# A change to a kernel

A Trainium2 kernel in Tile. Each change is traced through the code before it is run; then its result is given, and at the end why.

## The inputs

From the reference program:

~~~python
D_MODEL = 1024
BATCH = 1
SEQ = 2048
DEPTH = 1
HEAD_DIM = 64
N_HEADS_A = 8
N_KV_A = 2
GROUP_A = N_HEADS_A // N_KV_A
WINDOW_A = 128
N_HEADS_B = 8
DILATED_PATTERNS = ((128, 1), (512, 4), (2048, 16))
WIDTH_A = N_HEADS_A * HEAD_DIM
WIDTH_B = N_HEADS_B * HEAD_DIM
D_MIX = WIDTH_A + WIDTH_B
KV_WIDTH_A = N_KV_A * HEAD_DIM
D_IN_PROJ = WIDTH_A + 2 * KV_WIDTH_A + 3 * WIDTH_B
N_BIAS_HEADS = N_HEADS_A + N_HEADS_B
NUM_BUCKETS = 32
MAX_DISTANCE = 1024
D_FF = 4 * D_MODEL
PLE_DIM = 256
EPS = 1e-6
NEG = -1e30
kernel_name = "hybrid_wingqa_dilated_sandwich_layer"
_drawn_inputs = setup_inputs
def setup_inputs(seed: int = 0) -> dict:
    key = jax.random.key(seed)
    ks = jax.random.split(key, 20)
    nrm = lambda k, shape, scale: (jax.random.normal(k, shape, jnp.float32) * scale)
    gain = lambda k, n: 1.0 + nrm(k, (DEPTH, n), 0.02)
    return {
        "x": nrm(ks[0], (BATCH, SEQ, D_MODEL), 1.0),
        "p": nrm(ks[1], (DEPTH, BATCH, SEQ, PLE_DIM), 1.0),
        "rel_bias_table": nrm(ks[2], (NUM_BUCKETS, N_BIAS_HEADS), 0.5),
        "g_pre_mix": gain(ks[3], D_MODEL),
        "w_in": nrm(ks[4], (DEPTH, D_MODEL, D_IN_PROJ), D_MODEL ** -0.5),
        "sink_a": nrm(ks[5], (DEPTH, N_HEADS_A), 0.5),
        "g_out_a": gain(ks[6], WIDTH_A),
        "g_out_b": gain(ks[7], WIDTH_B),
        "w_o": nrm(ks[8], (DEPTH, D_MIX, D_MODEL), D_MIX ** -0.5),
        "g_post_mix": gain(ks[9], D_MODEL),
        "g_pre_mlp": gain(ks[10], D_MODEL),
        "w_up": nrm(ks[11], (DEPTH, D_MODEL, D_FF), D_MODEL ** -0.5),
        "w_down": nrm(ks[12], (DEPTH, D_FF, D_MODEL), D_FF ** -0.5),
        "g_post_mlp": gain(ks[13], D_MODEL),
        "w_ple_proj": nrm(ks[14], (DEPTH, PLE_DIM, D_MODEL), PLE_DIM ** -0.5),
        "w_ple_gate": nrm(ks[15], (DEPTH, D_MODEL, D_MODEL), D_MODEL ** -0.5),
        "b_ple_gate": nrm(ks[16], (DEPTH, D_MODEL), 0.02),
        "g_post_ple": gain(ks[17], D_MODEL),
    }
def setup_inputs(seed=0):
    import zlib
    import numpy as np
    out = dict(_drawn_inputs(seed))
    spreads = {}
    factors = {'sink_a': 8.0,
     'g_out_a': 21.637,
     'g_out_b': 22.469,
     'g_post_mix': 11.269,
     'g_pre_mlp': 15.962,
     'g_post_mlp': 18.641,
     'b_ple_gate': 29.97,
     'g_post_ple': 25.605}
    for name, (base, spread) in spreads.items():
        noise = np.random.default_rng([zlib.crc32(name.encode()), seed]).standard_normal(out[name].shape)
        drawn = base * np.exp(spread * noise) if base else spread * noise
        out[name] = __import__('jax').numpy.asarray(drawn.astype(out[name].dtype))
    for name, factor in factors.items():
        out[name] = (out[name] * factor).astype(out[name].dtype)
    return out
~~~

## The kernel

This version passes the check below. Parts that the changes do not touch are left out, as marked.

~~~python
import itertools
import math
from contextlib import ExitStack
import numpy as np
import concourse.bacc as _bacc
import concourse.bass as bass
import concourse.tile as tile
from concourse import mybir
from concourse.bass_utils import run_bass_kernel_spmd
F32 = mybir.dt.float32
F32R = mybir.dt.float32r
AF = mybir.ActivationFunctionType
ALU = mybir.AluOpType
PSUM = bass.MemoryType.PSUM
DRAM = bass.MemoryType.DRAM
D = 1024
S = 2048
DH = 64
NH = 8
R = 16
NA = 128
DIN = 2304
DFF = 4096
PLE = 256
EPS = 1e-6
BIG = 1e30
NR = 512
NREP = 36
PATTERNS = (1, 4, 16)
VA0, VA1 = 640, 768
def _bucket(rel):
    half, max_exact = 16, 8
    n = np.abs(rel)
    nf = np.maximum(n, 1).astype(np.float32)
    large = max_exact + (
        np.log(nf / np.float32(max_exact)) / np.float32(math.log(1024 / max_exact))
        * np.float32(half - max_exact)
    ).astype(np.int32)
    large = np.minimum(large, half - 1)
    return np.where(rel > 0, half, 0) + np.where(n < max_exact, n, large)
def _constants():
    rel = np.arange(NR) - 255
    onehot = np.zeros((32, 4, NR), np.float32)
    mask = np.zeros((16, 4, NR), np.float32)
    for i, (dil, half) in enumerate(((1, 128), (1, 64), (4, 64), (16, 64))):
        b = _bucket(rel * dil)
        onehot[b, i, np.arange(NR)] = 1.0
        mask[:, i, :] = np.where(np.abs(rel) <= half, 0.0, BIG)[None]
    return onehot, mask, np.repeat(np.eye(32, dtype=np.float32), 64, axis=1)
def layer(ctx, tc, a, out):
    nc = tc.nc
    pe, act, dve, pool, sp = nc.tensor, nc.scalar, nc.vector, nc.gpsimd, nc.sync
# ... lines 53 to 61 left out
    def bcast(ap2, n):
        return bass.AP(tensor=ap2.tensor, offset=ap2.offset, ap=[[0, 128], [1, n]])
    dram = ctx.enter_context(tc.tile_pool(name="dram", bufs=1, space=DRAM))
    cst = ctx.enter_context(tc.tile_pool(name="cst", bufs=1, reuse_waits="tile"))
    sml = ctx.enter_context(tc.tile_pool(name="sml", bufs=6, reuse_waits="tile"))
    qkd = [dram.tile([128, S], F32, name=f"qkd{i}") for i in range(13)]
    vad = dram.tile([S, 128], F32, name="vad")
    vb3 = dram.tile([16, 128, 512], F32, name="vb3")
    vb1a = dram.tile([4, 128, 512], F32, name="vb1a")
    vb1o = dram.tile([15, 128, 512], F32, name="vb1o")
    vb2a = dram.tile([16, 128, 512], F32, name="vb2a")
    vb2o = dram.tile([12, 128, 512], F32, name="vb2o")
    oad = dram.tile([512, S], F32, name="oad")
    obd = [dram.tile([384, 512], F32, name=f"obd{i}") for i in range(4)]
    mad = dram.tile([S, D], F32, name="mad")
    hd = dram.tile([S, D], F32, name="hd")
    br = dram.tile([4, 8, NR], F32, name="br")
    skew = [dram.tile([8, NREP, NR], F32, name=f"sk{i}") for i in range(4)]
    vsp = dram.tile([2, 128, 8, 512], F32, name="vsp")
    pled = dram.tile([S, D], F32, name="pled")
    ident = cst.tile([128, 128], F32, name="ident")
    sp.dma_start(ident, a["ident"])
    nhalf = cst.tile([128, 1], F32, name="nhalf")
    pool.memset(nhalf, -0.5)
    ones = cst.tile([128, 1], F32, name="ones")
    pool.memset(ones, 1.0)
    gains = {}
    def load_gain(n, *srcs):
        gains[n] = cst.tile([128, 8], F32, name=n + "_t")
        w = 8 // len(srcs)
        for i, src in enumerate(srcs):
            sp.dma_start(gains[n][:, w * i : w * i + w], src.rearrange("o (k p) -> p (o k)", p=128))
    def row_ap(v, off, ap):
        return bass.AP(tensor=v.tensor, offset=v.offset + off, ap=ap)
    def rstd_of(ms):
        v = sml.tile([128, 1], F32, name="var", tag="var")
        dve.tensor_scalar_add(v, ms, EPS)
        r = sml.tile([128, 1], F32, name="rstd", tag="rstd")
        pool.tensor_tensor(r, v, nhalf, op=ALU.pow)
        return r
    def rms(src, junk):
        ms = sml.tile([128, 1], F32, name="ms", tag="ms")
        act.activation(junk, src, AF.Square, scale=1.0 / 32.0, accum_out=ms)
        return rstd_of(ms)
    def split(src, hi, lo):
        act.activation(hi, src, AF.Copy)
        dve.tensor_sub(lo, src, hi.bitcast(F32))
    def split_scaled(src, hi, lo, g):
        act.activation(hi, src, AF.Copy, scale=g)
        dve.scalar_tensor_tensor(lo, src, g, hi.bitcast(F32), op0=ALU.mult, op1=ALU.subtract)
    def mm3(ps, n, lh, ll, rh, rl):
        for k in range(n):
            pe.matmul(ps, lh(k), rh(k), start=k == 0, stop=False)
            pe.matmul(ps, lh(k), rl(k), start=False, stop=False)
            pe.matmul(ps, ll(k), rh(k), start=False, stop=k == n - 1)
    def transpose_tile(src, nk, hi, lo, pst, tag):
        for k0 in range(0, nk, 4):
            n = min(4, nk - k0)
            ps = pst.tile([128, 4, 128], F32, name=tag, tag=tag)
            for k in range(n):
                pe.transpose(ps[:, k, :], src[:, 128 * (k0 + k) : 128 * (k0 + k) + 128], ident)
            split(ps[:, 0:n, :], hi[:, k0 : k0 + n], lo[:, k0 : k0 + n])
    flip = [0, 2]
    def evac(dst, src):
        flip[0] = (flip[0] + 1) % flip[1]
        if flip[0] == 0:
            act.activation(dst, src, AF.Copy)
        else:
            dve.tensor_copy(dst, src)
    def run_items(items, lag2=2, lag3=3):
        for t in range(len(items) + lag3):
            for lag, stage_ in ((0, 0), (lag2, 1), (lag3, 2)):
                if 0 <= t - lag < len(items):
                    items[t - lag][stage_]()
    chunk_of = {}
    for c0 in list(range(0, 640, 128)) + list(range(768, 1792, 128)):
        chunk_of[c0] = len(chunk_of)
    load_gain("pre_mix", a["g_pre_mix"])
    def mm3_pieces(ps, n, lh, ll, rh, rl, per=2):
        for k in range(n):
            pe.matmul(ps, lh(k), rh(k), start=k == 0, stop=False)
            pe.matmul(ps, lh(k), rl(k), start=False, stop=False)
            pe.matmul(ps, ll(k), rh(k), start=False, stop=k == n - 1)
            if k % per == per - 1:
                yield
    def run(gen):
        for _ in gen:
            pass
    stage = ExitStack()
    ox = stage.enter_context(tc.tile_pool(name="ox", bufs=1, side="right", reuse_waits="tile"))
    sg = stage.enter_context(tc.tile_pool(name="sg", bufs=2, side="right", reuse_waits="tile"))
    raws = stage.enter_context(tc.tile_pool(name="raws", bufs=2, side="right", reuse_waits="tile"))
    wcp = stage.enter_context(tc.tile_pool(name="wcp", bufs=2, side="right", reuse_waits="tile"))
    u23 = ExitStack()
    up23 = u23.enter_context(tc.tile_pool(name="up23", bufs=1, side="right", reuse_waits="tile"))
    u01 = ExitStack()
    up01 = u01.enter_context(tc.tile_pool(name="up01", bufs=1, reuse_waits="tile"))
    u = []
    for tb in range(4):
        p_ = up01 if tb < 2 else up23
        u.append((p_.tile([128, 8, 512], F32R, name=f"uhi{tb}"), p_.tile([128, 8, 512], F32R, name=f"ulo{tb}")))
    def load_raw(c):
        raw = raws.tile([128, 8, 128], F32, name="wraw", tag="wraw")
        sp.dma_start(raw, w_in[:, :, c : c + 128])
        return raw
    def split_chunk(w, raw, ks):
        for k in ks:
            split_scaled(raw[:, k], w[:, 0, k], w[:, 1, k], gains["pre_mix"][:, k : k + 1])
    def load_chunk(pl, c):
        w = pl.tile([128, 2, 8, 128], F32R, name="wc", tag="wc")
        split_chunk(w, load_raw(c), range(8))
        return w
    def proj_chunk(w, c, tb, psm, pst, tag):
        uh, ul = u[tb]
        ps = psm.tile([128, 512], F32, name="psm", tag="psm")
        yield from mm3_pieces(ps, 8, lambda k: w[:, 0, k], lambda k: w[:, 1, k], lambda k: uh[:, k], lambda k: ul[:, k])
        t = sg.tile([128, 512], F32, name="sgt", tag="sgt")
        if c == VA0:
            evac(t, ps)
            pt = pst.tile([128, 4, 128], F32, name=tag, tag=tag)
            for j in range(4):
                pe.transpose(pt[:, j, :], t[:, 128 * j : 128 * j + 128], ident)
            t = sg.tile([128, 512], F32, name="sgt", tag="sgt")
            evac(t, pt.rearrange("p j n -> p (j n)"))
            act.dma_start(vad[512 * tb : 512 * tb + 512, :].rearrange("(j a) n -> a j n", j=4),
                         t.rearrange("a (j n) -> a j n", j=4))
            return
        if c < 512 or 768 <= c < 1280:
            act.activation(t, ps, AF.Copy, scale=-0.125)
        else:
            act.activation(t, ps, AF.Copy)
        act.dma_start(qkd[chunk_of[c]][:, 512 * tb : 512 * tb + 512], t)
    def store_v(t, r):
        b4, c4 = r // 4, r % 4
        row, chunk = 512, 128 * 512
        act.dma_start(vb3[r], t)
        act.dma_start(row_ap(vb1o, 8 * r * row, [[chunk, 15], [row, 8], [1, 512]]), t[4:124])
        for i, p0 in ((0, 0), (2, 112)):
            act.dma_start(row_ap(vb1a, i * chunk + 8 * r * row, [[chunk, 2], [row, 8], [1, 512]]), t[p0 : p0 + 16])
        act.dma_start(row_ap(vb2a, 4 * c4 * chunk + 32 * b4 * row, [[chunk, 4], [row, 32], [1, 512]]), t)
        act.dma_start(row_ap(vb2o, 3 * c4 * chunk + 32 * b4 * row, [[chunk, 3], [row, 32], [1, 512]]), t[16:112])
    def natural(dst, src, half, eng):
        eng(dst.rearrange("p (a r) -> p a r", r=R)[:, :, 8 * half : 8 * half + 8], src.rearrange("p (r a) -> p a r", r=8))
    def a_half(q, pair, half):
        raw = raws.tile([128, S // 2], F32, name="wraw", tag="wraw")
        sp.dma_start(raw, qkd[pair][:, half * S // 2 : (half + 1) * S // 2])
        return lambda: natural(q, raw, half, pool.tensor_copy)
    with ExitStack() as st:
        pst = st.enter_context(tc.tile_pool(name="pst", bufs=3, space=PSUM, reuse_waits="tile"))
        psm = st.enter_context(tc.tile_pool(name="psm", bufs=5, space=PSUM, reuse_waits="tile"))
        with ExitStack() as st1:
            w1 = st1.enter_context(tc.tile_pool(name="w1", bufs=2, side="right", reuse_waits="tile"))
            xp = st1.enter_context(tc.tile_pool(name="xp", bufs=3, side="right", reuse_waits="tile"))
            def prep_tile(tb, j):
                xt = xp.tile([128, D], F32, name="xt", tag="xt")
                sp.dma_start(xt, x_v[4 * tb + j])
                xn = xp.tile([128, D], F32, name="xn", tag="xn", bufs=2)
                r = rms(xt, xn)
                pool.tensor_scalar(xn, xt, r, 1.0, op0=ALU.mult, op1=ALU.mult)
                ts_ = slice(128 * j, 128 * j + 128)
                transpose_tile(xn, 8, u[tb][0][:, :, ts_], u[tb][1][:, :, ts_], pst, "pst")
# ... lines 223 to 235 left out
        with ExitStack() as st1:
            tp = st1.enter_context(tc.tile_pool(name="tp", bufs=1, side="right", reuse_waits="tile"))
            tab = tp.tile([32, 16], F32, name="tab")
            sp.dma_start(tab, a["rel_bias_table"])
            oh = tp.tile([32, 4, NR], F32, name="oh")
            sp.dma_start(oh, a["onehot"])
            mk = tp.tile([16, 4, NR], F32, name="mk")
            sp.dma_start(mk, a["mask"])
            for c in (256, 384):
                w = load_chunk(wcp, c)
                for tb in range(4):
                    run(proj_chunk(w, c, tb, psm, pst, "pst"))
                    if c == 256:
                        ps = pst.tile([16, NR], F32, name="bps", tag="pst")
# ... lines 250 to 254 left out
        with ExitStack() as st1:
            wvp = st1.enter_context(tc.tile_pool(name="wvp", bufs=1, side="right", reuse_waits="tile"))
            wv = wvp.tile([128, 2, 8, 512], F32R, name="wv")
            for k in range(8):
                if k % 2 == 0:
                    raw = raws.tile([128, 2, 512], F32, name="wraw", tag="wraw")
                    sp.dma_start(raw, w_in[:, k : k + 2, 1792:2304])
                split_scaled(raw[:, k % 2], wv[:, 0, k], wv[:, 1, k], gains["pre_mix"][:, k : k + 1])
            for r in range(16):
                uh, ul = u[r // 4]
                ts_ = slice(128 * (r % 4), 128 * (r % 4) + 128)
                ps = psm.tile([128, 512], F32, name="psm", tag="psm")
                mm3(ps, 8, lambda k: uh[:, k, ts_], lambda k: ul[:, k, ts_], lambda k: wv[:, 0, k], lambda k: wv[:, 1, k])
                t = sg.tile([128, 512], F32, name="sgt", tag="sgt")
                act.activation(t, ps, AF.Copy)
                store_v(t, r)
        att_a = ExitStack()
        qp = att_a.enter_context(tc.tile_pool(name="qp", bufs=2, side="right", reuse_waits="tile"))
        kp = att_a.enter_context(tc.tile_pool(name="kp", bufs=1, side="right", reuse_waits="tile"))
        kts = []
        for o in (0, 1):
            kt = kp.tile([128, S], F32, name=f"kt{o}")
            if o == 0:
                sp.dma_start(kt, qkd[4])
            else:
                sp.dma_start(kt[0:64], qkd[4][64:128])
                sp.dma_start(kt[64:128], qkd[4][0:64])
            kts.append(kt)
        q_next = qp.tile([128, S], F32, name="q", tag="q")
        for half in range(2):
            a_half(q_next, 0, half)()
        for c in [c for p in range(4) for c in (768 + 128 * p, 1280 + 128 * p)]:
# ... lines 287 to 289 left out
            for tb in range(2):
# ... lines 291 to 293 left out
    psm = att_ps.enter_context(tc.tile_pool(name="psm", bufs=2, space=PSUM, reuse_waits="tile"))
    ps_o = att_ps.enter_context(tc.tile_pool(name="ps_o", bufs=1, space=PSUM, reuse_waits="tile"))
    ps_t = att_ps.enter_context(tc.tile_pool(name="ps_t", bufs=2, space=PSUM, reuse_waits="tile"))
    ps_s = att_ps.enter_context(tc.tile_pool(name="ps_s", bufs=3, space=PSUM, reuse_waits="tile"))
    ordered = att_ps.enter_context(ExitStack())
    ordered.enter_context(tc.manual_schedule(engines=set(ORDERED)))
    HH = [slice(0, 64), slice(64, 128)]
    attb = ExitStack()
    bpre = attb.enter_context(tc.tile_pool(name="bpre", bufs=1, reuse_waits="tile"))
    vps = {2: bpre}
    kps = [bpre, None]
    def load_q(pair):
        q = bpre.tile([128, S], F32, name="bq", tag="bq")
        sp.dma_start(q, qkd[5 + pair])
        return q
    def load_k(pair):
        k = kps[pair % 2].tile([128, S], F32, name="bk", tag="bk")
        sp.dma_start(k, qkd[9 + pair])
        return k
    def load_v(pair, p):
        cols = slice(128 * pair, 128 * pair + 128)
        srcs = ((vb1a, vb1o), (vb2a, vb2o), (vb3,))[p]
        v = vps[p].tile([128, (19, 28, 16)[p], 128], F32, name=f"v{p}", tag=f"v{p}")
        n = 0
        for src in srcs:
            sp.dma_start(v[:, n : n + src.shape[0]], src[:, :, cols].rearrange("c p n -> p c n"))
            n += src.shape[0]
        return v
    def load_b3(pair):
        bs = []
        for hh in range(2):
            b = bpre.tile([128, 128], F32, name="b3", tag=f"b3{hh}")
            sp.dma_start(b, row_ap(skew[3], (2 * pair + hh) * NREP * NR + 255, [[NR - 8, 16], [NR - 1, 8], [1, 128]]))
            bs.append(b)
        return bs
    def load_text(i, h):
        text = raws.tile([128, 384], F32, name="text", tag="wraw")
        sp.dma_start(text, row_ap(skew[i], h * NREP * NR + 127, [[NR - 8, 16], [NR - 1, 8], [1, 384]]))
        return text
    clock, todo = [0], {}
    def later(dt, fn):
        todo.setdefault(clock[0] + dt, []).append(fn)
    def tick():
        while clock[0] in todo:
            for fn in todo.pop(clock[0]):
                fn()
        clock[0] += 1
    class Pipe:
        def __init__(self, between):
            self.items, self.t, self.between = [], 0, between
        def step(self):
            for stage_, lag in ((0, 0), (3, 3), (2, 2), (1, 0)):
                if 0 <= self.t - lag < len(self.items):
                    self.items[self.t - lag][stage_]()
            self.between(self.t)
            tick()
            self.t += 1
        def push(self, items):
            for item in items:
                self.items.append(item)
                self.step()
        def drain(self):
            for _ in range(3):
                self.step()
    st_b = {}
    with ExitStack() as st:
        ap2 = st.enter_context(tc.tile_pool(name="ap2", bufs=1, reuse_waits="tile"))
        ep = st.enter_context(tc.tile_pool(name="ep", bufs=4, reuse_waits="tile"))
        pp = st.enter_context(tc.tile_pool(name="pp", bufs=4, reuse_waits="tile"))
        bp = st.enter_context(tc.tile_pool(name="bp", bufs=2, reuse_waits="tile"))
        nsink = ap2.tile([128, 8], F32, name="nsink")
        sp.dma_start(nsink, bcast(a["sink_a"], 8))
        dve.tensor_scalar_mul(nsink, nsink, -1.0)
        va = ap2.tile([128, 16, 128], F32, name="va")
        def bias_a(b, h):
            text = load_text(0, h)
            return lambda: pool.tensor_copy(b.rearrange("p (k r a) -> p k r a", k=3, r=R),
                                            text.rearrange("p (k a r) -> p k r a", k=3, r=R))
        def new_bias():
            return [bp.tile([128, 384], F32, name="bt", tag=f"bt{hh}") for hh in range(2)]
# ... lines 374 to 376 left out
        def prefetch_a(pair):
            q, b = qp.tile([128, S], F32, name="q", tag="q"), new_bias()
            st_a["next"] = (q, b)
            starts = [lambda: a_half(q, pair, 0), lambda: a_half(q, pair, 1), lambda: bias_a(b[0], 2 * pair),
                      lambda: bias_a(b[1], 2 * pair + 1)]
            for i, start in enumerate(starts):
                later(2 * i, lambda start=start: later(2, start()))
        for kb in range(16):
            sp.dma_start(va[:, kb, :], row_ap(vad, 8 * kb * 128, [[128 * 128, 16], [128, 8], [1, 128]]))
        def normalise():
            e, dn, off = st_a["rd"].pop(0)
            rd = sml.tile([128, 2], F32, name="rd", tag="rd")
            dve.reciprocal(rd, dn)
            for hh in range(2):
                pool.tensor_scalar(e[:, hh, off:384], e[:, hh, off:384], rd[:, hh : hh + 1], 1.0,
                                   op0=ALU.mult, op1=ALU.mult)
        def a_item(pair, n):
# ... lines 394 to 400 left out
            def scores():
                if n == 0:
                    st_a["q"], st_a["b"] = st_a["next"]
                if n == 3 and pair < 3:
                    prefetch_a(pair + 1)
                box.update(q=st_a["q"], b=st_a["b"])
                ps = box["ps"] = [ps_s.tile([128, 512], F32, name="ps_s", tag="ps_s") for _ in range(2)]
                for hh in range(2):
                    kk = kts[(hh + g) % 2].rearrange("p (r a) -> p r a", r=R)[HH[hh], :, 8 * lo_b : 8 * hi_b + 8]
                    pe.matmul(ps[hh][:, 0:w], box["q"][HH[hh], 128 * n : 128 * n + 128],
                              kk.rearrange("p r (k a) -> p k r a", a=8), start=True, stop=True)
            def probs():
                if st_a["rd"]:
                    normalise()
                e = box["e"] = ep.tile([128, 2, 392], F32, name="e", tag="e")
                pool.tensor_copy(e[:, :, 384], nsink[:, 2 * pair : 2 * pair + 2])
                dn = sml.tile([128, 2], F32, name="dn", tag="dn")
                for hh in range(2):
                    tm = sml.tile([128, 1], F32, name="tm", tag="tm")
# ... lines 420 to 426 left out
            def turn():
                box["et"] = []
                for hh in range(2):
                    pt = ps_t.tile([128, 4, 128], F32, name="pt", tag="pt")
                    for kb in range(nb):
                        pe.transpose(pt[:, kb, :], box["e"][:, hh, off + 128 * kb : off + 128 * kb + 128], ident)
                    et = pp.tile([128, 3, 128], F32, name="et", tag="et")
                    if hh:
                        act.activation(et[:, 0:nb], pt[:, 0:nb], AF.Copy)
                    else:
                        dve.tensor_copy(et[:, 0:nb], pt[:, 0:nb])
                    box["et"].append(et)
            def values():
                if n % 4 == 0:
                    st_a["po"] = ps_o.tile([128, 512], F32, name="po", tag="po")
                if n == 0:
                    st_a["o"] = ap2.tile([128, S], F32, name="oc", tag="oc")
# ... lines 444 to 456 left out
        def rest_of_qk():
            cs = [c for p in range(4) for c in (768 + 128 * p, 1280 + 128 * p)]
            w = w_next
            for i, c in enumerate(cs):
                nxt = raw = None
                for n, tb in enumerate((2, 3)):
                    for m, _ in enumerate(proj_chunk(w, c, tb, psm, ps_t, "pt")):
                        if i < 7 and n == 0 and m == 0:
                            raw = load_raw(cs[i + 1])
                            nxt = wcp.tile([128, 2, 8, 128], F32R, name="wc", tag="wc")
                        if i < 7 and 4 * n + m >= 3:
                            j = 4 * n + m - 3
                            split_chunk(nxt, raw, range(2 * j, min(2 * j + 2, 8)))
                        yield
                w = nxt
# ... lines 472 to 474 left out
        def feed(t):
            if t == 57:
                st_b["q"] = load_q(0)
                st_b["k"] = {0: load_k(0)}
                st_b["v"] = {(0, 2): load_v(0, 2)}
                st_b["b"] = {(0, 2): load_b3(0)}
            next(fill, None)
# ... lines 482 to 490 left out
    def load_o(pl, opl, otag, pst, tag, src, t, last=None):
        o = opl.tile([128, 4, 128], F32, name="o", tag=otag)
        n = 4 if last is None else 3
        sp.dma_start(o[:, 0:n], src[:, 128 * t : 128 * t + 128].rearrange("(c p) s -> p c s", p=128))
        def halves():
            oh_ = pl.tile([128, 4, 128], F32R, name="oh_", tag="oh_")
            ol_ = pl.tile([128, 4, 128], F32R, name="ol_", tag="ol_")
            split(o[:, 0:n], oh_[:, 0:n], ol_[:, 0:n])
            act.activation(o[:, 0:n], o[:, 0:n], AF.Square)
            if last is not None:
                split(last, oh_[:, 3], ol_[:, 3])
                act.activation(o[:, 3], last, AF.Square)
            pool.tensor_tensor(o[:, 0:2], o[:, 0:2], o[:, 2:4], op=ALU.add)
            pool.tensor_tensor(o[:, 0], o[:, 0], o[:, 1], op=ALU.add)
            return oh_, ol_
        def norm():
            ps = pst.tile([128, 1], F32, name="pss", tag=tag)
            pe.matmul(ps, o[:, 0], ones, start=True, stop=True)
            ms = sml.tile([128, 1], F32, name="mso", tag="mso")
            dve.tensor_scalar(ms, ps, 1.0 / 512.0, EPS, op0=ALU.mult, op1=ALU.add)
            ro = sml.tile([128, 1], F32, name="ro", tag="ro")
            pool.tensor_tensor(ro, ms, nhalf, op=ALU.pow)
            return ro
        return halves, norm
    def load_wo_k(pl, tag, bufs, kk):
        raw = raws.tile([128, 1024], F32, name="wraw", tag="wraw")
        sp.dma_start(raw, w_o[:, kk, :])
        def halves():
            w = pl.tile([128, 2, 8, 128], F32R, name="wo", tag=tag, bufs=bufs).rearrange("p t k n -> p t (k n)")
            split_scaled(raw, w[:, 0], w[:, 1], gains["out"][:, kk : kk + 1])
            return w[:, 0], w[:, 1]
        return halves
    def load_wo(grp, to):
        def part(k):
            if k < 4:
                halves = load_wo_k(*((wcp, "wc", 2) if k < 2 else (wop, f"wo{k}", 1)), 4 * grp + k)
                later(2, lambda: (to.append(halves()), part(k + 1)))
        part(0)
    A1 = [0, 8, 112, 120] + [8 * c - 4 for c in range(1, 16)]
    wopx = ExitStack()
    wop = wopx.enter_context(tc.tile_pool(name="wop", bufs=2, side="right", reuse_waits="tile"))
    om = ox.tile([128, S], F32, name="om")
    with ExitStack() as st:
        bm = st.enter_context(tc.tile_pool(name="bm", bufs=1, reuse_waits="tile"))
        ep = st.enter_context(tc.tile_pool(name="ep", bufs=3, reuse_waits="tile"))
        pp = st.enter_context(tc.tile_pool(name="pp", bufs=2, reuse_waits="tile"))
        bp = st.enter_context(tc.tile_pool(name="bp", bufs=1, reuse_waits="tile"))
        xp = st.enter_context(tc.tile_pool(name="xp", bufs=1, side="right", reuse_waits="tile"))
        kps[1] = vps[0] = vps[1] = bm
        ops_ = bm.tile([128, 4, S], F32, name="ops")
        def op_of(pair, p):
            return (1, 2, 0 if pair % 2 == 0 else 3)[p]
        def load_bias(pair, i):
            bs = []
            def copies(text, b):
                for v in range(3):
                    src = text[:, 64 * v : 64 * v + 256]
                    if i == 1:
                        pool.tensor_copy(b[:, v].rearrange("p (k r a) -> p k r a", k=2, r=R),
                                         src.rearrange("p (k a r) -> p k r a", k=2, r=R))
                    else:
                        pool.tensor_copy(b[:, v].rearrange("p (k b a) -> p k b a", k=2, b=4),
                                         src.rearrange("p (k a b) -> p k b a", k=2, b=4))
            def part(hh):
                text, b = load_text(i, 2 * pair + hh), bs[hh]
                later(2, lambda: copies(text, b))
            for hh in range(2):
                bs.append(bp.tile([128, 3, 256], F32, name=f"b{i}", tag=f"b{i}{hh}"))
                later(hh, lambda hh=hh: part(hh))
            return bs
        def views(t, p):
            if p == 0:
                return t.rearrange("p (r a) -> p r a", r=R)
            return t.rearrange("p (b c a) -> p b c a", b=4, c=4)
        mixers = []
        sel = xp.tile([32, S], F32R, name="sel")
        def load_sel():
            def part(hf):
                raw = raws.tile([32, S // 2], F32, name="sraw", tag="wraw")
                sp.dma_start(raw, a["sel"][:, hf * S // 2 : (hf + 1) * S // 2])
                later(2, lambda: act.activation(sel[:, hf * S // 2 : (hf + 1) * S // 2], raw, AF.Copy))
            part(0)
            part(1)
        def b_item(pair, p, bank, half):
# ... lines 575 to 579 left out
            def place(j):
                q, qn, kk, v = box["q"], box["qn"], box["k"], box["vt"]
                if p == 0:
# ... lines 583 to 585 left out
                    return (qn[:, 128 * n : 128 * n + 128],
                            views(kk, 0)[:, :, a0 : a0 + 16].rearrange("p r (k a) -> p k r a", k=2), var,
                            [v[:, A1.index(a0 + 8 * c)] for c in range(2)])
                if p == 1:
                    c4, m = bank, j
                    var = 2 if m == 0 else (0 if m == 3 else 1)
                    a0 = 32 * m - 32 + 16 * var
                    return (qn[:, 512 * m + c4 : 512 * m + 512 : 4],
                            views(kk, 1)[:, :, c4, a0 : a0 + 64].rearrange("p b (k a) -> p k b a", k=2), var,
                            [v[:, 4 * c4 + a0 // 32 + c if a0 % 32 == 0 else 16 + 3 * c4 + a0 // 32 + c] for c in range(2)])
                r = 4 * bank + j
                rs = slice(128 * r, 128 * r + 128)
                return q[:, rs], kk[:, rs], None, [v[:, r]]
            def scores():
                if first_ and p == 2:
# ... lines 601 to 607 left out
                    st_b["tm"] = [bp.tile([128, 32], F32, name=f"tm{i}", tag=f"tm{i}", bufs=2) for i in range(3)]
                    st_b["dn"] = [bp.tile([128, 32], F32, name=f"dn{i}", tag=f"dn{i}", bufs=2) for i in range(3)]
                    st_b["qn"] = bm.tile([128, S], F32, name="qn", tag="qn")
# ... lines 611 to 615 left out
                ps = box["ps"] = [ps_s.tile([128, 512], F32, name="ps_s", tag="ps_s") for _ in range(2)]
# ... lines 617 to 622 left out
            def probs():
                e = box["e"] = ep.tile([128, 2, 512], F32, name="e", tag="e")
# ... lines 625 to 637 left out
            def turn():
                box["et"] = []
                for hh in range(2):
                    pt = ps_t.tile([128, 512], F32, name="pt", tag="pt")
# ... lines 642 to 646 left out
                    et = pp.tile([128, 512], F32, name="et", tag="et")
# ... lines 648 to 651 left out
            def values():
                if half == 0:
                    st_b["po"] = ps_o.tile([128, 512], F32, name="po", tag="po")
# ... lines 655 to 675 left out
        def mix(pair, tms, dns):
            sd = dram.tile([4, 32, 128], F32, name=f"sd{pair}")
            sv = xp.tile([32, 2, 3, 128], F32, name="sv", tag="sv")
            lo_ = min(op_of(pair, p) for p in range(3))
            s0, s2 = 1 - lo_, op_of(pair, 2) - lo_
            for kind, srcs in enumerate((tms, dns)):
                px = ps_t.tile([32, 3, 128], F32, name="px", tag="pt")
                for p in range(3):
                    pe.transpose(px[:, p, :], srcs[p], ident)
                tr = xp.tile([32, 2, 128], F32, name="tr", tag=f"tr{kind}")
# ... lines 686 to 698 left out
            mn = xp.tile([32, 128], F32, name="mn", tag="mn")
            dve.tensor_tensor(mn, sv[:, 0, 0, :], sv[:, 0, 1, :], op=ALU.min)
            dve.tensor_tensor(mn, mn, sv[:, 0, 2, :], op=ALU.min)
            wt = xp.tile([32, 3, 128], F32, name="wt", tag="wt")
# ... lines 703 to 707 left out
            z = xp.tile([32, 128], F32, name="z", tag="mn")
            dve.tensor_add(z, wd[:, 0, :], wd[:, 1, :])
            dve.tensor_add(z, z, wd[:, 2, :])
            rz = xp.tile([32, 128], F32, name="rz", tag="rz")
            dve.reciprocal(rz, z)
            dve.tensor_mul(wt, wt, rz.unsqueeze(1).to_broadcast([32, 3, 128]))
            ch = xp.tile([32, 3, 128], F32R, name="ch", tag="ch")
            cl = xp.tile([32, 3, 128], F32R, name="cl", tag="cl")
            act.activation(ch, wt, AF.Copy)
            yield
            dve.tensor_sub(cl, wt, ch.bitcast(F32))
            order = range(8) if pair < 3 else (4, 5, 6, 7, 0, 1, 2, 3)
            for n, rr in enumerate(order):
                for r in (2 * rr, 2 * rr + 1):
                    ps = ps_s.tile([128, 512], F32, name="cps", tag="ps_s")
# ... lines 723 to 736 left out
        def wo_first():
# ... lines 738 to 743 left out
            for t in range(16):
                ro = norm()
                for hf in range(2):
                    cs = slice(512 * hf, 512 * hf + 512)
                    ps = psm.tile([128, 512], F32, name="psm", tag="psm")
# ... lines 749 to 757 left out
                    mx = sg.tile([128, 512], F32, name="sgt", tag="sgt")
# ... lines 759 to 763 left out
        def ple():
            pw = [pl.tile([128, S], F32R, name="pw", tag=tag).rearrange("p (k n) -> p k n", k=2)
                  for pl, tag in ((bpre, "bk"), (bpre, "bq"))]
            raw = []
            for k in range(2):
                raw.append(raws.tile([128, 1024], F32, name="wraw", tag="wraw"))
# ... lines 770 to 773 left out
            def fetch(t):
                p_t = raws.tile([128, PLE], F32, name="p_t", tag="wraw")
                sp.dma_start(p_t, p_v[t])
                return p_t
            def prep(p_t):
                ph_ = wop.tile([128, 4, 128], F32R, name="oh_", tag="oh_")
                pl_ = wop.tile([128, 4, 128], F32R, name="ol_", tag="ol_")
                transpose_tile(p_t, 2, ph_, pl_, ps_t, "pt")
                return ph_, pl_
# ... lines 783 to 786 left out
            for t in range(16):
                ph_, pl_ = cur
                p0, p1 = p1, fetch(t + 2) if t < 14 else None
                for hf in range(2):
                    cs = slice(512 * hf, 512 * hf + 512)
                    ps = psm.tile([128, 512], F32, name="psm", tag="psm")
# ... lines 793 to 796 left out
                    mx = sg.tile([128, 512], F32, name="sgt", tag="sgt")
# ... lines 798 to 802 left out
        def advance():
            for m in list(mixers):
                if next(m, 0) == 0:
                    mixers.remove(m)
        def feed_b(t):
            advance()
            if 11 <= t < 84:
                if t % 12 != 5:
                    next(fill1, None)
            elif t >= 84:
                if t == 84:
                    run(fill1)
                    load_wo(1, st_b["wb"])
                if t >= 86:
                    next(fill2)
# ... lines 818 to 831 left out
    vtp = mlp.enter_context(tc.tile_pool(name="vtp", bufs=1, reuse_waits="tile"))
    def new_vt(i):
        return [vtp.tile([128, 8, 512], F32R, name=f"vt{i}{j}", tag=f"vt{i}{j}") for j in range(2)]
    vt = [new_vt(0), new_vt(1)]
    count = [0, 0]
    def f_weights(fc):
        i = count[0] % 2
        count[0] += 1
        uh = fu[i].tile([128, 8, 256], F32R, name="uph", tag=f"uph{i}")
        ul = fu[i].tile([128, 8, 256], F32R, name="upl", tag=f"upl{i}")
        for k4 in range(2):
            raw = fr.tile([128, 4, 256], F32, name="upraw", tag="wraw")
# ... lines 844 to 848 left out
        for f in range(2):
            i = count[1] % 3
            count[1] += 1
            raw = fr.tile([128, D], F32, name="dnraw", tag="wraw")
            sp.dma_start(raw, w_dn[:, 2 * fc + f, :])
            th = fd[i].tile([128, D], F32R, name="dnh", tag=f"dnh{i}")
            tl = fd[i].tile([128, D], F32R, name="dnl", tag=f"dnl{i}")
# ... lines 856 to 858 left out
    with ExitStack() as st:
        h2 = st.enter_context(tc.tile_pool(name="h2", bufs=3, reuse_waits="tile"))
        np_ = st.enter_context(tc.tile_pool(name="np_", bufs=3, reuse_waits="tile"))
        vs_ = st.enter_context(tc.tile_pool(name="vs_", bufs=2, reuse_waits="tile"))
        mp = st.enter_context(tc.tile_pool(name="mp", bufs=3, side="right", reuse_waits="tile"))
        gp = st.enter_context(tc.tile_pool(name="gp", bufs=1, side="right", reuse_waits="tile"))
        psm = itertools.cycle([st.enter_context(tc.tile_pool(name=f"psm{i}", bufs=1, space=PSUM, reuse_waits="tile"))
                               for i in range(5)])
        pst = st.enter_context(tc.tile_pool(name="pst", bufs=3, space=PSUM, reuse_waits="tile"))
        wb = st_b["wb"]
        gb = gp.tile([128, D], F32, name="gb")
        sp.dma_start(gb, bcast(a["g_post_mix"], D))
        def c_item(t):
            box = {}
            def s1():
                box["o"] = load_o(h2, h2, "o", pst, "pst", obd[t // 4], t % 4, om[:, 128 * t : 128 * t + 128])
                box["o"] = (*box["o"][0](), box["o"][1]())
                mx = mp.tile([128, D], F32, name="mx", tag="mx", bufs=4)
                sp.dma_start(mx, mad[128 * t : 128 * t + 128, :])
                xt = mp.tile([128, D], F32, name="xt", tag="xt")
                sp.dma_start(xt, x_v[t])
                box.update(mx=mx, xt=xt)
            def s2():
                oh_, ol_, ro = box["o"]
                mx, xt = box["mx"], box["xt"]
                for hf in range(2):
                    cs = slice(512 * hf, 512 * hf + 512)
                    ps = next(psm).tile([128, 512], F32, name="psm", tag="psm")
# ... lines 887 to 889 left out
                vn = np_.tile([128, D], F32, name="vn", tag="vn")
# ... lines 891 to 898 left out
            def s3():
# ... lines 900 to 906 left out
                vs = vs_.tile([128, 8, 128], F32, name="vs", tag="vs")
                for k0 in (0, 4):
                    ps = pst.tile([128, 4, 128], F32, name="pst", tag="pst")
# ... lines 910 to 918 left out
    with ExitStack() as st:
        stack = [st]
        def right(name, bufs=1):
            return (stack[-1]).enter_context(tc.tile_pool(name=name, bufs=bufs, side="right", reuse_waits="tile"))
# ... lines 923 to 928 left out
        psu = stack[1].enter_context(tc.tile_pool(name="psu", bufs=2, space=PSUM, reuse_waits="tile"))
        psd = stack[1].enter_context(tc.tile_pool(name="psd", bufs=4, space=PSUM, reuse_waits="tile"))
        gb = acp.tile([128, D], F32, name="gb")
        sp.dma_start(gb, bcast(a["g_post_mlp"], D))
        def post(half, accs, tiles=range(8)):
            for t in tiles:
                r16 = 8 * half + t
                acc = accs[t]
                h1 = fr.tile([128, D], F32, name="h1", tag="wraw")
                sp.dma_start(h1, hd[128 * r16 : 128 * r16 + 128, :])
                ms = sml.tile([128, 2], F32, name="ms2", tag="ms2")
                for hf in range(2):
                    junk = rp.tile([128, 512], F32, name="rl", tag="rl")
                    act.activation(junk, acc[:, 512 * hf : 512 * hf + 512], AF.Square, scale=1.0 / 32.0,
                                   accum_out=ms[:, hf : hf + 1])
                mt = sml.tile([128, 1], F32, name="mt", tag="mt")
# ... lines 945 to 950 left out
        for half in range(2):
            accs = None
            for fc in range(16):
# ... lines 954 to 956 left out
                ah = [ap_.tile([128, 1024], F32R, name="ah", tag="ah") for _ in range(2)]
                al = [ap_.tile([128, 1024], F32R, name="al", tag="al") for _ in range(2)]
                for i in range(2):
                    for f in range(2):
                        fs = slice(128 * f, 128 * f + 128)
                        ps = psu.tile([128, 512], F32, name="psu", tag=f"psu{i}")
                        mm3(ps, 8, lambda k: uh[:, k, fs], lambda k: ul[:, k, fs],
                            lambda k: vt[i][0][:, k, :], lambda k: vt[i][1][:, k, :])
                        rl = rp.tile([128, 512], F32, name="rl", tag="rl")
# ... lines 966 to 969 left out
                    if fc == 15:
                        vt[i] = new_vt(i)
                        for k in range(0, 8, 2):
                            raw = fr.tile([128, 2, 512], F32, name="vraw", tag="wraw")
# ... lines 974 to 979 left out
                if fc == 0:
                    accs = [acp.tile([128, D], F32, name=f"acc{t}", tag=f"acc{t}") for t in range(8)]
                for t in range(8):
                    tk = slice(128 * t, 128 * t + 128)
                    for hf in range(2):
                        cs = slice(512 * hf, 512 * hf + 512)
                        ps = psd.tile([128, 512], F32, name="psd", tag="psd")
# ... lines 987 to 994 left out
        hp = st.enter_context(tc.tile_pool(name="hp", bufs=2, reuse_waits="tile"))
        wp = st.enter_context(tc.tile_pool(name="wp", bufs=1, reuse_waits="tile"))
        pst = st.enter_context(tc.tile_pool(name="pst", bufs=3, space=PSUM, reuse_waits="tile"))
        psm = st.enter_context(tc.tile_pool(name="psm", bufs=5, space=PSUM, reuse_waits="tile"))
        gp = wp.tile([128, D], F32, name="gp")
        bb = wp.tile([128, D], F32, name="bb")
        def d_item(t):
            box = {}
            def s1():
                h = hp.tile([128, D], F32, name="h2", tag="h2", bufs=3)
                sp.dma_start(h, hd[128 * t : 128 * t + 128, :])
                pl = hp.tile([128, D], F32, name="pl", tag="pl", bufs=3)
                sp.dma_start(pl, pled[128 * t : 128 * t + 128, :])
                if t == 1:
                    sp.dma_start(bb, bcast(a["b_ple_gate"], D))
                    sp.dma_start(gp, bcast(a["g_post_ple"], D))
                box.update(h=h, pl=pl)
            def s2():
                hh_ = hp.tile([128, 8, 128], F32R, name="hh_", tag="hh_")
                hl_ = hp.tile([128, 8, 128], F32R, name="hl_", tag="hl_")
                transpose_tile(box["h"], 8, hh_, hl_, pst, "pst")
                box.update(hh=hh_, hl=hl_)
            def s3():
                y = hp.tile([128, D], F32, name="y", tag="y")
                if t == 15:
                    ms = sml.tile([128, 2], F32, name="ms2", tag="ms2")
                for hf in range(2):
                    cs = slice(512 * hf, 512 * hf + 512)
                    ps = psm.tile([128, 512], F32, name="psm", tag="psm")
# ... lines 1024 to 1036 left out
                else:
                    mt = sml.tile([128, 1], F32, name="mt", tag="mt")
# ... lines 1039 to 1043 left out
            def s0():
                if t < 8:
                    post(*pending, [t])
# ... lines 1047 to 1049 left out
NAMES = ("x", "p", "rel_bias_table", "g_pre_mix", "w_in", "sink_a", "g_out_a", "g_out_b", "w_o", "g_post_mix",
         "g_pre_mlp", "w_up", "w_down", "g_post_mlp", "w_ple_proj", "w_ple_gate", "b_ple_gate", "g_post_ple")
ORDERED = (mybir.EngineType.PE, mybir.EngineType.Activation, mybir.EngineType.DVE, mybir.EngineType.Pool, mybir.EngineType.SP)
def kernel(**inputs):
# ... lines 1054 to 1060 left out
    aps = {
        n: nc.dram_tensor(f"in_{n}_dram", v.shape, mybir.dt.from_np(v.dtype), kind="ExternalInput").ap()
        for n, v in arrays.items()
    }
    out = nc.dram_tensor("out_0_dram", (1, S, D), F32, kind="ExternalOutput").ap()
# ... lines 1066 to 1070 left out
~~~

## The check

Each version is built for the chip and then run in the instruction-level simulator with its race detector on. The run must end, and the outputs must be finite and agree with the reference within bounds. A version can fail by a data race, a semaphore race, a deadlock, NaN or inf, wrong values, a read of memory that it has not written, or a refusal by the build. The simulator fills memory that was never written with NaN and refuses most reads of bytes that still belong to an earlier tile. Tile gives a tile its slot at its first write; tiles of one tag take their slots in the order in which the code first writes them, while other ready work may be reordered; a deadlock over slots is found when the kernel is built.

## Change 1, to the kernel above

~~~diff
--- before.py
+++ after.py
@@ -69,8 +69,6 @@
     vb3 = dram.tile([16, 128, 512], F32, name="vb3")
     vb1a = dram.tile([4, 128, 512], F32, name="vb1a")
     vb1o = dram.tile([15, 128, 512], F32, name="vb1o")
-    vb2a = dram.tile([16, 128, 512], F32, name="vb2a")
-    vb2o = dram.tile([12, 128, 512], F32, name="vb2o")
     oad = dram.tile([512, S], F32, name="oad")
     obd = [dram.tile([384, 512], F32, name=f"obd{i}") for i in range(4)]
     mad = dram.tile([S, D], F32, name="mad")
@@ -191,15 +189,6 @@
         else:
             act.activation(t, ps, AF.Copy)
         act.dma_start(qkd[chunk_of[c]][:, 512 * tb : 512 * tb + 512], t)
-    def store_v(t, r):
-        b4, c4 = r // 4, r % 4
-        row, chunk = 512, 128 * 512
-        act.dma_start(vb3[r], t)
-        act.dma_start(row_ap(vb1o, 8 * r * row, [[chunk, 15], [row, 8], [1, 512]]), t[4:124])
-        for i, p0 in ((0, 0), (2, 112)):
-            act.dma_start(row_ap(vb1a, i * chunk + 8 * r * row, [[chunk, 2], [row, 8], [1, 512]]), t[p0 : p0 + 16])
-        act.dma_start(row_ap(vb2a, 4 * c4 * chunk + 32 * b4 * row, [[chunk, 4], [row, 32], [1, 512]]), t)
-        act.dma_start(row_ap(vb2o, 3 * c4 * chunk + 32 * b4 * row, [[chunk, 3], [row, 32], [1, 512]]), t[16:112])
     def natural(dst, src, half, eng):
         eng(dst.rearrange("p (a r) -> p a r", r=R)[:, :, 8 * half : 8 * half + 8], src.rearrange("p (r a) -> p a r", r=8))
     def a_half(q, pair, half):
@@ -267,26 +256,29 @@
                 mm3(ps, 8, lambda k: uh[:, k, ts_], lambda k: ul[:, k, ts_], lambda k: wv[:, 0, k], lambda k: wv[:, 1, k])
                 t = sg.tile([128, 512], F32, name="sgt", tag="sgt")
                 act.activation(t, ps, AF.Copy)
-                store_v(t, r)
+                act.dma_start(vb3[r], t)
         att_a = ExitStack()
         qp = att_a.enter_context(tc.tile_pool(name="qp", bufs=2, side="right", reuse_waits="tile"))
         kp = att_a.enter_context(tc.tile_pool(name="kp", bufs=1, side="right", reuse_waits="tile"))
         kts = []
-        for o in (0, 1):
-            kt = kp.tile([128, S], F32, name=f"kt{o}")
-            if o == 0:
-                sp.dma_start(kt, qkd[4])
-            else:
-                sp.dma_start(kt[0:64], qkd[4][64:128])
-                sp.dma_start(kt[64:128], qkd[4][0:64])
-            kts.append(kt)
-        q_next = qp.tile([128, S], F32, name="q", tag="q")
-        for half in range(2):
-            a_half(q_next, 0, half)()
+        def load_group_a():
+            for o in (0, 1):
+                kt = kp.tile([128, S], F32, name=f"kt{o}")
+                if o == 0:
+                    sp.dma_start(kt, qkd[4])
+                else:
+                    sp.dma_start(kt[0:64], qkd[4][64:128])
+                    sp.dma_start(kt[64:128], qkd[4][0:64])
+                kts.append(kt)
+            q_next = qp.tile([128, S], F32, name="q", tag="q")
+            for half in range(2):
+                a_half(q_next, 0, half)()
+            return q_next
         for c in [c for p in range(4) for c in (768 + 128 * p, 1280 + 128 * p)]:
             w = load_chunk(wcp, c)
             if c == 1664:
                 w_next = load_chunk(wcp, 768)
+                q_next = load_group_a()
             for tb in range(2):
                 run(proj_chunk(w, c, tb, psm, pst, "pst"))
     u01.close()
@@ -310,14 +302,28 @@
         k = kps[pair % 2].tile([128, S], F32, name="bk", tag="bk")
         sp.dma_start(k, qkd[9 + pair])
         return k
+    VROW, VCHUNK = 512, 128 * 512
+    def relay_v():
+        n = 8 * VROW
+        sp.dma_start(row_ap(vb1o, 0, [[n, 16], [VCHUNK, 15], [1, n]]), row_ap(vb3, 4 * VROW, [[VCHUNK, 16], [n, 15], [1, n]]))
+        for i, a0 in ((0, 0), (2, 112)):
+            sp.dma_start(row_ap(vb1a, i * VCHUNK, [[n, 16], [VCHUNK, 2], [1, n]]),
+                         row_ap(vb3, a0 * VROW, [[VCHUNK, 16], [n, 2], [1, n]]))
     def load_v(pair, p):
-        cols = slice(128 * pair, 128 * pair + 128)
-        srcs = ((vb1a, vb1o), (vb2a, vb2o), (vb3,))[p]
-        v = vps[p].tile([128, (19, 28, 16)[p], 128], F32, name=f"v{p}", tag=f"v{p}")
-        n = 0
-        for src in srcs:
-            sp.dma_start(v[:, n : n + src.shape[0]], src[:, :, cols].rearrange("c p n -> p c n"))
-            n += src.shape[0]
+        c0 = 128 * pair
+        cols = slice(c0, c0 + 128)
+        v = vps[p].tile([128, (19, 32, 16)[p], 128], F32, name=f"v{p}", tag=f"v{p}")
+        if p == 2:
+            sp.dma_start(v, vb3[:, :, cols].rearrange("c p n -> p c n"))
+        elif p == 0:
+            sp.dma_start(v[:, 0:4, :], vb1a[:, :, cols].rearrange("c p n -> p c n"))
+            sp.dma_start(v[:, 4:19, :], vb1o[:, :, cols].rearrange("c p n -> p c n"))
+        else:
+            for b4 in range(4):
+                for n, a0 in ((0, 0), (16, 16)):
+                    m = 15 if n and b4 == 3 else 16
+                    sp.dma_start(v[32 * b4 : 32 * b4 + 32, n : n + m, :],
+                                 row_ap(vb3, 4 * b4 * VCHUNK + a0 * VROW + c0, [[VROW, 32], [32 * VROW, m], [1, 128]]))
         return v
     def load_b3(pair):
         bs = []
@@ -381,8 +387,6 @@
                       lambda: bias_a(b[1], 2 * pair + 1)]
             for i, start in enumerate(starts):
                 later(2 * i, lambda start=start: later(2, start()))
-        for kb in range(16):
-            sp.dma_start(va[:, kb, :], row_ap(vad, 8 * kb * 128, [[128 * 128, 16], [128, 8], [1, 128]]))
         def normalise():
             e, dn, off = st_a["rd"].pop(0)
             rd = sml.tile([128, 2], F32, name="rd", tag="rd")
@@ -472,6 +476,9 @@
         fill = rest_of_qk()
         for _ in range(5):
             next(fill)
+        for kb in range(16):
+            sp.dma_start(va[:, kb, :], row_ap(vad, 8 * kb * 128, [[128 * 128, 16], [128, 8], [1, 128]]))
+        relay_v()
         def feed(t):
             if t == 57:
                 st_b["q"] = load_q(0)
@@ -592,7 +599,7 @@
                     a0 = 32 * m - 32 + 16 * var
                     return (qn[:, 512 * m + c4 : 512 * m + 512 : 4],
                             views(kk, 1)[:, :, c4, a0 : a0 + 64].rearrange("p b (k a) -> p k b a", k=2), var,
-                            [v[:, 4 * c4 + a0 // 32 + c if a0 % 32 == 0 else 16 + 3 * c4 + a0 // 32 + c] for c in range(2)])
+                            [v[:, 4 * c4 + a0 // 32 + c + (16 if a0 % 32 else 0)] for c in range(2)])
                 r = 4 * bank + j
                 rs = slice(128 * r, 128 * r + 128)
                 return q[:, rs], kk[:, rs], None, [v[:, r]]
~~~

### Trace

1. Hunks in order.
 (a) DRAM tiles `vb2a`, `vb2o` go.
 (b) `store_v` goes.
 (c) The V loop stores only `vb3[r]`. The `kt0`/`kt1`/`q` loads move into `load_group_a()`, called at `c == 1664`.
 (d) `relay_v` copies `vb3` to `vb1o`/`vb1a` on SP. `load_v` reads `vb3` directly for p == 1, and tag `v1` grows from 28 to 32 chunks.
 (e) The `va` loads move behind five steps of `fill`, and `relay_v()` follows them.
 (f) The index into `v` for p == 1 changes.

2. Does `relay_v` write the old bytes of `vb1o`? Old: chunk c, row 8r+j came from `t[4+8c+j]` of tile r. New destination: `[[n,16],[VCHUNK,15],[1,n]]`, n = 4096. For r=0, c=0 it is rows 0..7 of chunk 0, from source rows 4..11 of `vb3[0]`. For r=7, c=7 it is rows 56..63 of chunk 7, from rows 60..67. For r=15, c=14 it is rows 120..127 of chunk 14, from rows 116..123. All agree.

3. And `vb1a`? i=0 takes a0=0: chunks 0 and 1 get rows 0..7 and 8..15. i=2 takes a0=112: chunks 2 and 3 get rows 112..119 and 120..127. This is the old mapping, and all 4 x 128 rows are written. Each destination element is named once within a DMA, as the DMA page of the Trainium skill requires. The outer dim of 16 uses 16 engines, and each run is 16 KiB.

4. Who orders `relay_v` after the stores? The source is `vb3` under its own tile name, written by `act.dma_start(vb3[r], t)` for all 16 r before this point. Tile tracks that read after write, as it tracked `row_ap(vad, ...)` against the `vad` stores. `load_v(pair, 0)` then reads `vb1a`/`vb1o` after `relay_v` in program order on tracked tiles. Nothing here makes SP wait for something issued later.

5. Does `load_v` for p == 1 fetch the right rows? The source offset is `4*b4*VCHUNK + a0*VROW + c0`, with steps of 1 row (32) and 32 rows (m).
 - b4=0, n=0, k=0: rows 0..31 of r=0 go to partitions 0..31. The old `vb2a` chunk 0 is the same.
 - b4=2, k=6: 192 rows past r=8 is r=9, rows 64..95. Old: c4=1, m=2, chunk 6. Same.
 - b4=3, n=16, m=15, k=14: 448+16 rows past r=12 is r=15, rows 80..111. Legal.
 - b4=0, n=16, k=15: 496 rows past r=0 is r=3, row 112, running to row 15 of r=4. In bounds and written, though mixed.

6. Is chunk 31, unwritten in partitions 96..127, ever read? `place` gives a0 = 0, 16, 48, 64 for m = 0..3. Only 16 and 48 take `+16`, with a0//32 + c in 0..2. The largest index is 16 + 12 + 2 = 30. The spilled chunks 19, 23, 27 and 31 are never taken. Old `16 + 3*c4 + a0//32 + c` held rows 16+32(a0//32+c), as the new chunk does. Even a0 gives 0..15. The values hold.

7. Are the moved group-A loads safe? `kt` reads `qkd[4]`, chunk 512; its producer is in left-out lines 223 to 235 or just before, still earlier in the code. The printed loop from 768 on writes indices 5 and up. `a_half` takes `wraw` slots after the raws of chunks 1664 and 768, whose splits are already coded. `q_next` is returned and bound before use. No cycle is visible.

8. The `va` loads: `va` is read in `values`, partly left out, which runs from the later attention items. The loads still precede the definition of `feed`. The three relay DMAs sit behind them on SP.

9. Space: `v1` grows by 4 x 512 = 2048 bytes per partition in `bm`. Does phase B hold it? The pools open together, in bytes:
 - `ox` 8192; `sg` 4096; `raws` 8192; `wcp` 16384.
 - `wop`: `oh_`, `ol_` 2 x 2 x 2048 = 8192, plus `wo2`, `wo3` 16384; 24576.
 - Running 61440.
 - `bpre`: `bq` 8192, `bk` 8192, `v2` 8192, two `b3` 1024; 25600. Running 87040.
 - `bm`: `ops` 32768, `v0` 9728, `v1` 16384, `bk` 8192, `qn` 8192; 75264. Running 162304.
 - `ep` 3 x 4096 = 12288; `pp` 2 x 2048 = 4096. Running 178688.
 - `bp`: four biases of 3072 and twelve slots of 128; 13824. Running 192512.
 - `xp`: `sel` 8192, `sv` 3072, two `tr` 2048, `mn` 512, `wt` 1536, `rz` 512, `ch` and `cl` 3072; 18944. Running 211456.

10. The small pools: tiles are padded to 32 bytes per partition. `cst` has `ident` 512, `nhalf` and `ones` 64, and at least two gains of 32, so 640 or more. `sml` has bufs=6, so 192 per tag: `var`, `rstd`, `ms`, `rd`, `dn`, `tm`, `mso`, `ro` give 1536. The total is about 213632, more with `ms2` and `mt`.

11. Against the limit: the SBUF page of the Trainium skill gives 224 KiB less a 16 KiB descriptor scratch, about 208 KiB, which is 212992. The new sum is over by roughly 640 bytes. The old sum was 2048 less, about 211584, inside by about 1400. So the count agrees with a passing version before and crosses the limit after. The squeezed depths in this phase (`ep` 3, `pp` 2, `bp` 1, against 4, 4, 2 in phase A) point the same way.

12. What could undo this? The constructor in left-out lines 1054 to 1060 could shrink the scratch, and the closings of `u23` and `att_a` are unseen. They were taken as closed, which is the favourable reading. Without padding of the small tiles the sum would be near 212300 and fit.

13. Weighing: layout, indices, ordering and unwritten bytes all close. The one open fault is the 2 KiB growth of `v1` in a phase with about 1.4 KiB to spare by the printed tiles. It would be met first, while pools are being placed. The forecast is a refusal for lack of space, with real doubt because the exact limit in force is not printed; otherwise the version should pass.

Verdict before the run: the build refuses it (chance of passing: 46 in 100).

### Result

The version was refused by the build.

~~~text
ValueError: Not enough space for pool "xp" with 18.5 kb per partition, max_allocated=0 in MemoryType.SB. There was 17.3125 kb per partition left
  Pool allocated at kernel.py:545
  line 1073, in kernel: with tile.TileContext(nc, schedule_with_timeline_sim=True) as tc, ExitStack() as ctx:
~~~

## Trying a fix

Steps 9 to 11 found this fault. Pool `xp` needs 18.5 kb and 17.3125 kb are left, 1216 bytes short; `v1` grew by 2048. Dropping only chunk 31 returns 512 bytes, so all four unread chunks, 19, 23, 27 and 31, must go.

~~~diff
--- before.py
+++ after.py
@@ -313,5 +313,5 @@
         c0 = 128 * pair
         cols = slice(c0, c0 + 128)
-        v = vps[p].tile([128, (19, 32, 16)[p], 128], F32, name=f"v{p}", tag=f"v{p}")
+        v = vps[p].tile([128, (19, 28, 16)[p], 128], F32, name=f"v{p}", tag=f"v{p}")
         if p == 2:
             sp.dma_start(v, vb3[:, :, cols].rearrange("c p n -> p c n"))
@@ -321,8 +321,11 @@
         else:
             for b4 in range(4):
-                for n, a0 in ((0, 0), (16, 16)):
-                    m = 15 if n and b4 == 3 else 16
-                    sp.dma_start(v[32 * b4 : 32 * b4 + 32, n : n + m, :],
-                                 row_ap(vb3, 4 * b4 * VCHUNK + a0 * VROW + c0, [[VROW, 32], [32 * VROW, m], [1, 128]]))
+                sp.dma_start(v[32 * b4 : 32 * b4 + 32, 0:16, :],
+                             row_ap(vb3, 4 * b4 * VCHUNK + c0, [[VROW, 32], [32 * VROW, 16], [1, 128]]))
+                for c4 in range(4):
+                    n = 16 + 3 * c4
+                    sp.dma_start(v[32 * b4 : 32 * b4 + 32, n : n + 3, :],
+                                 row_ap(vb3, (4 * b4 + c4) * VCHUNK + 16 * VROW + c0,
+                                        [[VROW, 32], [32 * VROW, 3], [1, 128]]))
         return v
     def load_b3(pair):
@@ -600,5 +603,5 @@
                     return (qn[:, 512 * m + c4 : 512 * m + 512 : 4],
                             views(kk, 1)[:, :, c4, a0 : a0 + 64].rearrange("p b (k a) -> p k b a", k=2), var,
-                            [v[:, 4 * c4 + a0 // 32 + c + (16 if a0 % 32 else 0)] for c in range(2)])
+                            [v[:, 4 * c4 + a0 // 32 + c if a0 % 32 == 0 else 16 + 3 * c4 + a0 // 32 + c] for c in range(2)])
                 r = 4 * bank + j
                 rs = slice(128 * r, 128 * r + 128)
~~~

With 28 chunks `v1` gives back 2048 bytes, so about 19.3125 kb stand before `xp`, which needs 18.5 kb. The three offset chunks of each `c4` hold rows 16 to 111 of tile `4 * b4 + c4`, and the index matches that packing. All 28 chunks are written in all four partition groups. There are 20 loads for `v1` instead of 8, each of three dims. The remaining risk is a fault in the relay or the moved loads that the refusal hid. Chance of passing: 84 in 100.

The patched version passed the check.

The run confirms that the refusal was one of space, and that the relay, the moved loads and the packed index agree in the simulator; the patched version was not run on a chip. The patch cures the fault: pattern 1 still loads straight from `vb3`. It gives up the single offset load per `b4`, taking 20 DMAs instead of 8. "all four unread chunks" "must go" is false: dropping three returns 1536 bytes, above the shortage, so a 29-chunk layout would also have had room.

## Why change 1 failed

The rule comes from the message: a pool must fit in what the earlier pools left of each partition. `xp` is opened after `bm`, so growth in `bm` is paid for there. What protected these lines before the change was the compact layout of `v1`: 28 chunks left 19776 bytes where `xp` is placed, 832 more than it asks.

On a chip. The build refuses this version, so no program exists and nothing reaches a chip.

The trace in hindsight. Steps 9 to 11 decided it: the list of pools in step 9 gives `xp` as 18944 bytes, exactly what the message asks. In step 11, "over by roughly 640 bytes" is false: the shortage is 18944 - 17728 = 1216. In the same step "inside by about 1400" is false, and step 13 repeats it as "about 1.4 KiB to spare": the room was 2048 - 1216 = 832. The sum in step 10 was a floor: it left out `ms2` and `mt`, and counted only "at least two gains". The result settles the doubts of step 12: whatever the left-out lines set or close, too little was left for `xp`. Step 8 rested on a partly left-out `values`; the patched version keeps its moved loads and passed. The layout work of steps 2 to 6 recounts correctly, except that "Even a0" in step 6 has to be read as multiples of 32, since 16 and 48 are even too. Its list of chunks never taken is what the patched version drops. The runs showed no second fault.

To carry over. When a change enlarges a tile in a phase whose pools nearly fill a partition, add up in bytes every pool open together, including those opened later. The refusal may name a pool that the change never touched.
